# A change to a kernel

A Trainium2 kernel in raw Bass. Each change is traced through the code before it is run; then its result is given, and at the end why.

## The inputs

From the reference program:

~~~python
D_MODEL = 1024
BATCH = 1
SEQ = 256
DEPTH = 2
N_A_LAYERS = DEPTH // 2
N_B_LAYERS = DEPTH - N_A_LAYERS
RMS_EPS = 1e-6
RET_HEADS = 4
RET_QK_DIM = D_MODEL // RET_HEADS
RET_V_DIM = 2 * D_MODEL // RET_HEADS
RET_CHUNK = 128
RET_IN = 2 * RET_HEADS * RET_QK_DIM + 2 * RET_HEADS * RET_V_DIM
FFN_HIDDEN = ((8 * D_MODEL + 3 * 256 - 1) // (3 * 256)) * 256
NSA_HEADS = 16
NSA_GROUPS = 4
NSA_REP = NSA_HEADS // NSA_GROUPS
NSA_HEAD_DIM = 64
CMP_LEN = 32
CMP_STRIDE = 16
CMP_HIDDEN = 256
SEL_LEN = 64
SEL_TOPK = 16
WINDOW = 512
Q_BLOCK = 128
NSA_IN = NSA_HEADS * NSA_HEAD_DIM + 3 * NSA_HEADS
KV_SHARED_OUT = 6 * NSA_GROUPS * NSA_HEAD_DIM
REL_BUCKETS = 32
REL_MAX_DIST = 128
DEPTH_2 = 1
CTX_LEN = 256
GRID_W = 64
EPS = 1e-6
CHUNK = 128
A_GROUPS = 8
A_WIDTH = 1024
A_GROUP_DIM = A_WIDTH // A_GROUPS
N_HEADS = 16
N_KV_HEADS = 4
HEAD_DIM = 64
B_WIDTH = N_HEADS * HEAD_DIM
KV_WIDTH = N_KV_HEADS * HEAD_DIM
WINDOW_2 = 128
BLOCK = 128
ROPE_BASE = 10000.0
OFF_U = 0
def setup_inputs(seed=0):
    out = dict(first_inputs(seed))
    for name, value in second_inputs(seed + 1).items():
        if name != "x":
            out[name + "_2"] = value
    return out
def setup_inputs(seed=0):
    import zlib
    import numpy as np
    out = dict(_drawn_inputs(seed))
    spreads = {}
    factors = {'ctx_2': 8.0,
     'c_ctx_2': 8.0,
     'b_ada_2': 8.0,
     'norm1_g_2': 8.0,
     'b_merge_gate_2': 8.0,
     'gmlp_ln_g_2': 8.0,
     'gmlp_ln_b_2': 8.0,
     'b_spatial_2': 8.0,
     'attn_sink_2': 8.0,
     'w_proj_b_2': 5.398,
     'norm2_g_2': 8.0,
     'w_router_2': 3.566,
     'w_exp_gate_2': 3.777,
     'w_exp_up_2': 3.515,
     'w_exp_down_2': 3.51}
    for name, (base, spread) in spreads.items():
        noise = np.random.default_rng([zlib.crc32(name.encode()), seed]).standard_normal(out[name].shape)
        drawn = base * np.exp(spread * noise) if base else spread * noise
        out[name] = __import__('jax').numpy.asarray(drawn.astype(out[name].dtype))
    for name, factor in factors.items():
        out[name] = (out[name] * factor).astype(out[name].dtype)
    return out
~~~

## The kernel

This version passes the check below. Parts that the changes do not touch are left out, as marked.

~~~python
from contextlib import ExitStack
import numpy as np
import concourse.bass as bass
from concourse import mybir
F32 = mybir.dt.float32
F32R = mybir.dt.float32r
ALU = mybir.AluOpType
ACT = mybir.ActivationFunctionType
AX_X = mybir.AxisListType.X
P = 128
D = 1024
T = 256
# ... lines 13 to 29 left out
EXPERTS = 16
CAP = 2 * T // EXPERTS
# ... lines 32 to 35 left out
UNIT = 2048
RING = 6
EUNIT = 4096
E_UNITS = 12
E_LOADS = E_UNITS * 16
E_MEM = ("ring0", "ring1", "arena1", "late0", "late1", "arena0")
E_FIRST = [(5, 0), (2, 0), (2, 1), (0, 0), (0, 1), (1, 0), (1, 1), (3, 0), (3, 1), (4, 1), (4, 0), (5, 0), (2, 0), (2, 1)]
E_PLACE = E_FIRST + [((0, 1, 3, 4, 2)[(g // 2 - 7) % 5], g % 2) for g in range(len(E_FIRST), E_LOADS)]
E_EARLY = (2, 6, 1, 4, 0, 5, 3, 7, 8, 10, 9)
E_LATER = [(11, 1), (12, 1), (13, 1), (14, 2)] + [(g, 2) for g in range(16, E_LOADS - 2, 2)] + \
    [(E_LOADS - 2, 1), (E_LOADS - 1, 1)]
# ... lines 47 to 57 left out
E_TOLD, E_FREE = expert_counts()
# ... lines 59 to 114 left out
def program(nc, a, out):
    ctx = ExitStack()
    with ctx:
        def sb(name, shape, dtype=F32):
            return ctx.enter_context(nc.sbuf_tensor(name, shape, dtype))
        def sem(name):
            return ctx.enter_context(nc.semaphore(name))
        ring_and_tables = sb("dense_ring_and_tables", [P, 4 * EUNIT])
        ring_mem = ring_and_tables[:, 0:3 * EUNIT].rearrange("p (i n) -> p i n", i=3)
        ring_tail = ring_and_tables[:, 3 * EUNIT:4 * EUNIT]
# ... lines 125 to 127 left out
        with nc.sbuf_tensor("split_operands", [P, 3, EUNIT], F32R) as split_mem:
            pass
        late_and_tokens = sb("late_expert_slots_and_tokens", [P, 3 * EUNIT + 3 * DC * T])
        x_raw = split_mem[:, 2, :]
        f_hi, f_lo = f_split[:, 0], f_split[:, 1]
        ring = [ring_mem[:, i // 2, (i % 2) * UNIT:(i % 2) * UNIT + UNIT] for i in range(RING)]
        w_hi, w_lo = split_mem[:, 0:2, 0:UNIT], split_mem[:, 0:2, UNIT:2 * UNIT]
        x_hi = x_raw[:, 0:DC * T].rearrange("p (k t) -> p k t", k=DC)
        x_lo = x_raw[:, DC * T:2 * DC * T].rearrange("p (k t) -> p k t", k=DC)
        ada_rows = ring_tail[:, UNIT:UNIT + 512]
        cbias = ring_tail[:, UNIT + 512:UNIT + 1024].rearrange("p (h t n) -> p h t n", h=HEADS, t=2)
        vw_tok = ring_tail[:, UNIT + 1024:2 * UNIT].rearrange("p (k t) -> p k t", k=4)
        tokens = late_and_tokens[:, 3 * EUNIT:].rearrange("p (k t) -> p k t", t=T)
# ... lines 141 to 150 left out
        early = ring_tail[:, UNIT + 1024:2 * UNIT]
# ... lines 152 to 155 left out
        smalls = sb("small_weights", [P, 2 * HD + DC * EXPERTS])
# ... lines 157 to 215 left out
        ada_slots = [ring_tail[:, 0:UNIT], sq.rearrange("p k t -> p (k t)"), at(32, UNIT), at(40, UNIT)]
        ada_accs = [ring_tail[:, UNIT:2 * UNIT], ring_tail[:, 0:UNIT]]
# ... lines 218 to 241 left out
        wr_shifted = smalls[:, 0:DC * EXPERTS].rearrange("p (k e) -> p k e", k=DC)
# ... lines 243 to 261 left out
        expert_mem = [ring_and_tables[:, i * 2 * EUNIT:(i + 1) * 2 * EUNIT] for i in range(2)] + \
            [at(30, 2 * EUNIT)] + [late_and_tokens[:, i * 2 * EUNIT:(i + 1) * 2 * EUNIT] for i in range(2)] + [at(0, EUNIT)]
# ... lines 264 to 271 left out
        e_landed = [sem(f"expert_landed{i}") for i in range(2 * len(E_MEM) - 1)]
# ... lines 273 to 306 left out
        f_gate = sem("f_gate")
        f_sc = sem("f_sc")
        vn_ev = sem("vn_ev")
        kc_ev = sem("kc_ev")
        ada_landed = [sem("ada_landed0"), sem("ada_landed1")]
        ada_add = sem("ada_add")
        ada_ev = sem("ada_ev")
        ada_tr = sem("ada_summed_or_turned")
        ada_mod = sem("ada_mod")
        gains_set = sem("gains_set")
        qk_rot = sem("qk_rot")
        qk_done = sem("qk_done")
        v_ev = sem("v_ev")
        g_sc = sem("g_sc")
        g_ev = sem("g_ev")
        og_done = sem("og_done")
        sc_mm = sem("sc_mm")
        sc_ev = sem("sc_ev")
        o_mm = sem("o_mm")
        osq = sem("osq")
        oss = sem("oss")
        oroot = sem("oroot")
        on_ev = sem("on_ev")
        f_act = sem("f_act")
        f_hidden = sem("f_hidden")
        kv_ev = sem("kv_ev")
        shift_in = sem("shift_in")
        kd_in = sem("kd_in")
        blocks_set = sem("blocks_set")
        c_kvev = sem("c_kvev")
        nq_ev = sem("nq_ev")
        s_mm = sem("s_mm")
        s_add = sem("s_add")
        s_neg = sem("s_neg")
        s_exp = sem("s_exp")
        s_inv = sem("s_inv")
        s_fac = sem("s_fac")
        s_p = sem("s_p")
        s_tr = sem("s_tr")
        s_trev = sem("s_trev")
        cc_pe = sem("cmp_scores_then_turned")
        cc_dve = sem("cmp_added_less_max_scaled")
        cc_act = sem("cmp_exp_then_pT")
        s_pv = sem("s_pv")
        s_ov = sem("s_ov")
        ctx_in = sem("ctx_in")
        mod_scaled = sem("mod_scaled")
        ln_root = sem("ln_root")
        ln_in = sem("ln_in")
        va_ev = sem("va_ev")
        ln_seq = sem("ln_seq")
        ua_ev = sem("ua_ev")
        sp_mm = sem("sp_mm")
        sp_add = sem("sp_add")
        ya_done = sem("ya_done")
        qw_ev = sem("qw_ev")
        qp_mm = sem("qp_mm")
        q_sin = sem("q_sin")
        q_rot = sem("q_rot")
        vw_ev = sem("vw_ev")
        kd2_in = sem("kd2_in")
        gt_ev = sem("gt_ev")
        gt_sig = sem("gt_sig")
        pab_ev = sem("pab_ev")
        merged = sem("merged")
        x2_done = sem("x2_done")
        tok_mm = sem("tok_mm")
        rows_ev = sem("token_rows_ev")
        fold_mm = sem("fold_mm")
        wr_set = sem("wr_set")
        lgc_ev = sem("lgc_ev")
        part_mm = sem("part_mm")
        lgp_ev = sem("lgp_ev")
        ssp_ev = sem("ssp_ev")
        moe_root = sem("moe_root")
        fin_mm = sem("fin_mm")
        fin_root = sem("fin_root")
        fin_ev = sem("fin_ev")
        r_seq = sem("router_seq")
        r_exp = sem("router_exp")
        r_tr = sem("router_tr")
        r_pos = sem("router_pos")
        pick_set = sem("pick_set")
        xe_mm = sem("xe_mm")
        xe_ev = sem("xe_ev")
        cur_set = sem("cur_set")
        e_act = sem("e_act")
        e_hset = sem("e_hset")
        ep_tr = sem("ep_tr")
        ep_ev = sem("ep_ev")
        eh_tr = sem("eh_tr")
        eh_ev = sem("eh_ev")
        ed_ev = sem("ed_ev")
        moe_mm = sem("moe_mm")
        out_done = sem("out_done")
        block = ctx.enter_context(nc.Block())
        def col_src(w, n0):
            return w.rearrange("(k p) n -> p k n", p=P)[:, :, n0:n0 + 256] if isinstance(n0, int) else \
                w.rearrange("(k p) n -> p k n", p=P)[:, :, bass.ds(n0, 256)]
        def row_src(w, u):
            v = w.rearrange("(c p) n -> p c n", p=P)
            return v[:, 2 * u:2 * u + 2, :] if isinstance(u, int) else v[:, bass.ds(u * 2, 2), :]
        def slot8(U):
            return ring[U % RING].rearrange("p (k n) -> p k n", k=8)
        def slot4(U):
            return ring[U % RING].rearrange("p (k n) -> p k n", k=4)
        def half_src(w, n0, half):
            return w.rearrange("(k p) n -> p k n", p=P)[:, 4 * half:4 * half + 4, n0:n0 + 512]
        def slot2(U):
            return ring[U % RING].rearrange("p (c n) -> p c n", c=2)
        def xe(k):
            return xe_low[:, k, :] if k < 4 else xe_high[:, k - 4, :]
        def xe_place(j):
            part, k = divmod(j, 8)
            bank = ((6, 6, 7, 7, 5, 5, 6, 6), (6, 6, 7, 7, 6, 6, 7, 7))[part][k]
            return part, k, ps[:, bank, (k % 2) * T:(k % 2) * T + T]
        def eslot(g, n=1):
            i, half = E_PLACE[g]
            return expert_mem[i][:, half * EUNIT:(half + n) * EUNIT]
        def parts_of(U):
            b = SPLIT_NO[U] % 2
            return [w[:, b, :].rearrange("p (k n) -> p k n", k=8) for w in (w_hi, w_lo)]
        @block.sync
        def _(sp):
            def load(U, src, k, round_=0):
                dst = {8: slot8, 4: slot4, 2: slot2}[k](U) if k else ring[U % RING]
                V = U - RING
                if V in WHOLE:
                    sp.wait_ge(used, V + 1 + round_ * 6)
                elif V >= 0:
                    sp.wait_ge(lo_ready, 2 * SPLIT_NO[V] + 2 + round_ * 12)
                sp.dma_start(dst, src).then_inc(landed[U % RING], 16)
            w_in = a["ret_w_in"]
            order = [c for hd in range(4) for c in (hd, 4 + hd)] + list(range(8, 24))
            ada_v = a["w_ada_2"].rearrange("(k p) n -> p k n", p=P)
            first = col_src(w_in, 256 * order[0])
            for half in range(2):
                k = slice(4 * half, 4 * half + 4)
                sp.dma_start(h[:, k, :], a["x_rows"].rearrange("p (k t) -> p k t", k=DC)[:, k, :]).then_inc(x_in[half], 16)
# ... lines 446 to 452 stand in the diff
                    sp.wait_ge(ss_ready, 1)
                elif n == 8:
                    sp.wait_ge(xhi_ready, X_RO + 8)
                    sp.wait_ge(xlo_ready, X_RO + 8)
                if n % 8 >= 2:
                    sp.wait_ge(ada_add, n - 1)
                r = ADA_BLOCKS[b]
                sp.dma_start(ada_slots[2 * b + n % 2],
                             ada_v[:, k, UNIT * r:UNIT * r + UNIT]).then_inc(ada_landed[n % 2], 16)
            after = {9: 0, 10: 1, 13: 2, 16: 3, 18: 4, 19: 5, 20: 6, 21: 7}
            for u in range(1, 24):
                if 8 <= u < 16:
                    load(U_RET + u, half_src(w_in, 2 * D + 512 * ((u - 8) // 2), u % 2), 4)
                else:
                    load(U_RET + u, col_src(w_in, 256 * order[u]), 8)
                if u in after:
                    load_ada(after[u])
            for u in range(8):
                load(U_RO + u, row_src(a["ret_w_out"], u), 2)
            for u in range(3 * PAIRS):
                if u == 3 * PAIRS - 2:
                    load_ada(15)
                load(U_F0 + u, a["ffn_units0"][u], 0)
                if u % 3 == 0 and 9 <= u <= 27:
                    load_ada(8 + u // 3 - 3)
            def ffn(U0):
                w1, w2 = a["ffn_w_in1"], a["ffn_w_out1"]
                def gu(U, j, r=0):
                    load(U, col_src(w1, j * 256), 8, r)
                    load(U + 1, col_src(w1, j * 256 + HID), 8, r)
                gu(U0, 0)
                gu(U0 + 2, 1)
                load(U0 + 4, row_src(w2, 0), 2)
                with sp.Fori(0, (PAIRS - 3) // 2) as i:
                    for c in range(2):
                        gu(U0 + 5 + 3 * c, i * 2 + (2 + c), i)
                        load(U0 + 7 + 3 * c, row_src(w2, i * 2 + (1 + c)), 2, i)
                gu(U0 + 29, 10)
                load(U0 + 31, row_src(w2, 9), 2)
                load(U0 + 32, row_src(w2, 10), 2)
            for u, c in enumerate((0, 1, 2, 4, 3, 5)):
                load(U_KV + u, col_src(a["kv_w"], 256 * c), 8)
            for u in range(2):
                for kind, w in enumerate(("cmp_w1_k", "cmp_w1_v")):
                    load(U_W1 + 2 * u + kind, a[w].rearrange("(c p) n -> p c n", p=P)[:, 8 * u:8 * u + 8, :], 8)
            for u in range(4):
                load(U_NQ + u, col_src(a["nsa_w_in"], 256 * u), 8)
            for u in range(8):
                load(U_ADA + u, ada_v[:, u, 0:UNIT], 0)
            for u in range(4):
                load(U_NO + u, row_src(a["nsa_w_out"], u), 2)
            ffn(U_F1)
            for u, c in enumerate(IN2_ORDER):
                if u < 4:
                    load(U_IN2 + u, half_src(a["w_in_2"], D + 512 * (u // 2), u % 2), 4)
                else:
                    load(U_IN2 + u, col_src(a["w_in_2"], 256 * c), 8)
            for U0, w in ((U_PA, "w_proj_a_2"), (U_PB, "w_proj_b_2"), (U_WO, "w_out_2")):
                for u in range(4):
                    load(U0 + u, row_src(a[w], u), 2)
                if U0 == U_PB:
                    sp.wait_ge(s_mm, 2 * HEADS)
                    load_expert(2)
                    sp.wait_ge(s_pv, 2 * HEADS)
                    load_expert(6)
                    sp.wait_ge(xhi_ready, X_PA + 4)
                    sp.wait_ge(xlo_ready, X_PA + 4)
                    load_expert(1)
            sp.wait_ge(lo_ready, 2 * SPLIT_NO[U_PB + 3] + 2)
            load_expert(4)
            sp.wait_ge(merged, 4)
            load_expert(0)
            for g, U in ((5, U_WO + 1), (3, U_WO + 3)):
                sp.wait_ge(lo_ready, 2 * SPLIT_NO[U] + 2)
                load_expert(g)
            sp.wait_ge(used, U_END - 1)
            load_expert(7)
            sp.wait_ge(used, U_END)
            load_expert(8)
            load_expert(10)
            sp.wait_ge(tok_mm, 4)
            load_expert(9)
            for g, n in E_LATER:
                sp.wait_ge(e_used, E_FREE[g])
                load_expert(g, n)
            for t in range(2):
                sp.wait_ge(fin_ev, t + 1)
                sp.dma_start(out[t * P:t * P + P, :], o_tok[:, t, :]).then_inc(out_done, 16)
            sp.wait_ge(out_done, 32)
        def taken(eng, U, r=0):
            eng.wait_ge(used, r * 6 + (U + 1) if not isinstance(r, int) else U + 1)
        def split_hi(act, U, r=0):
# ... lines 545 to 548 left out
            for q in range(2):
                c = slice(q * UNIT // 2, (q + 1) * UNIT // 2)
                act.activation(w_hi[:, n % 2, c], ring[U % RING][:, c], ACT.Copy).then_inc(hi_ready, 1)
        def split_lo(dve, U, r=0):
            n = SPLIT_NO[U]
            for q in range(2):
                c = slice(q * UNIT // 2, (q + 1) * UNIT // 2)
# ... lines 556 to 559 left out
        def quarter_hi_split(act, U, i):
            c = slice(i * UNIT // 4, (i + 1) * UNIT // 4)
            act.activation(w_hi[:, SPLIT_NO[U] % 2, c], ring[U % RING][:, c],
                           ACT.Copy).then_inc((quarter_hi, hi_ready)[i % 2], 1)
        def quarter_lo_split(dve, n, i):
            U = JOINTS[n]
            s, c = SPLIT_NO[U], slice(i * UNIT // 4, (i + 1) * UNIT // 4)
# ... lines 567 to 575 left out
        def pair_lo(dve, x0, u, src):
            dve.wait_ge(xhi_ready, x0 + u + 1)
            c = slice(2 * (u % 4), 2 * (u % 4) + 2)
# ... lines 579 to 602 left out
        def head_parts(hd):
            return slice(64 * (hd % 2), 64 * (hd % 2) + 64), hd // 2, hd // (HEADS // GROUPS)
# ... lines 605 to 610 left out
        def _(pe):
            def take(U, r=0):
                pe.wait_ge(landed[U % RING], r * (96 // RING) + 16 * (U // RING + 1))
            def warm(n, bank, c0):
                for _ in range(n):
                    pe.matmul(ps[:, bank, c0:c0 + P], ones[:], ones[:], start=True, stop=True)
# ... lines 617 to 688 left out
            def row_T(U, x, banks, first, last, r=0, free=None):
# ... lines 690 to 692 left out
                for b in range(8):
                    if free and b % 2 == 0 and free[b // 2]:
                        pe.wait_ge(*free[b // 2])
                    for c in range(2):
                        for i, (w, v) in enumerate(((hi, x[0]), (hi, x[1]), (lo, x[0]))):
                            mm = pe.matmul(acc_chunk(banks, b), w[:, c, b * P:b * P + P], v[:, c, :],
                                           start=first and c == 0 and i == 0 and b % 2 == 0,
                                           stop=last and c == 1 and i == 2, skip_group_check=True)
                    if last and b in (1, 3, 5):
# ... lines 702 to 809 left out
            warm(10, 1, 0)
# ... lines 811 to 843 left out
            warm(14, 1, 0)
# ... lines 845 to 916 left out
            for kind in range(2):
                for c in range(2):
                    rows = slice(64 * kind, 64 * kind + 60)
# ... lines 920 to 931 left out
            for g in range(GROUPS):
                rows, o = slice(64 * (g % 2), 64 * (g % 2) + 64), 64 + HD * (g // 2)
# ... lines 934 to 949 left out
            def n_values(p):
# ... lines 951 to 956 left out
                for odd in range(2):
                    pp, ch, g = head_parts(2 * p + odd)
                    outs.append((odd, ps[pp, 6, 0:T], slice(g * HD, g * HD + HD), g))
# ... lines 960 to 966 left out
                rows = slice(32 * (p % 4), 32 * (p % 4) + 32)
# ... lines 968 to 1018 left out
            pe.matmul(ps[:, 7, 0:EXPERTS], ones[:], wr_sum, start=True, stop=False, skip_group_check=True)
# ... lines 1020 to 1178 left out
            for t in range(2):
                mm = pe.matmul(ps[:, 6, t * EXPERTS:(t + 1) * EXPERTS], lg_part[:, t * P:t * P + P], fold[:, 0:16],
# ... lines 1181 to 1185 left out
            for t in range(2):
                mm = pe.transpose(ps[0:EXPERTS, 5, t * P:t * P + P], aff[:, t, :], ident)
            mm.then_inc(r_tr, 1)
            warm(20, 6, 0)
            pe.wait_ge(r_seq, R_MASK)
            for t in range(2):
                mm = pe.transpose(ps[:, 7, t * EXPERTS:(t + 1) * EXPERTS], rank_work[0:EXPERTS, 1, t * P:t * P + P],
                                  ident[0:EXPERTS, 0:EXPERTS])
            mm.then_inc(r_tr, 1)
            warm(2, 6, 0)
            pe.wait_ge(r_seq, R_MASKT)
            m = [e_small[:, 1, t * EXPERTS:(t + 1) * EXPERTS] for t in range(2)]
            pe.matmul(ps[:, 4, 0:2 * EXPERTS], tab("tri"), e_small[:, 1, 0:2 * EXPERTS], start=True, stop=False,
                      skip_group_check=True)
            pe.matmul(ps[:, 4, EXPERTS:2 * EXPERTS], ones[:], m[0], start=False, stop=True,
                      skip_group_check=True).then_inc(r_pos, 1)
            warm(5, 6, 0)
            def gather(j):
                part, k, dst = xe_place(j)
                if j >= 8:
                    pe.wait_ge(pick_set, 2)
                if j >= 6:
                    pe.wait_ge(xe_ev, {6: 2, 8: 8, 10: 8, 12: 10, 14: 12}[j - j % 2])
                c = slice(2 * P * (k // 2) + k % 2, 2 * P * (k // 2 + 1), 2)
                for t in range(2):
                    mm = pe.matmul(dst, token_rows[t][:, c], pick[:, t, part * T:part * T + T],
                                   start=k % 2 == 0 and t == 0, stop=t == 1, skip_group_check=True)
                mm.then_inc(xe_mm, 1)
            def moe(n, told=None):
                pe.wait_ge(ed_ev, n)
                for t in range(2):
                    for half in range(2):
                        pp = slice(64 * half, 64 * half + 64)
                        mm = pe.matmul(ps[:, 2 * t + half, :], e_pT[pp, t * P:t * P + P], e_y[pp, :],
                                       start=False, stop=n == EXPERTS, skip_group_check=True)
                    if n == EXPERTS:
                        mm.then_inc(fin_mm, 1)
                if n < EXPERTS:
                    mm.then_inc(moe_mm, 1)
            def expert(e):
                first = e == 0
                def etake(w):
                    g = e * E_UNITS + w
                    i, loads = E_TOLD[g]
                    pe.wait_ge(e_landed[i], 16 * loads)
                if not first:
                    pe.wait_ge(e_act, e)
                for part, bank in ((0, 4), (1, 5)):
                    if part and not first:
                        moe(e)
                        pe.wait_ge(e_hset, e)
                    for q in range(4):
                        w = 4 * part + q
                        if first and part == 0:
                            pe.wait_ge(xe_ev, 2 * q + 2)
                        etake(w)
                        sl = eslot(e * E_UNITS + w).rearrange("p (c n) -> p c n", c=2)
                        for c in range(2):
                            k = 2 * q + c
                            for j in range(4):
                                mm = pe.matmul(ps[32 * j:32 * j + 32, bank, :], xe(k)[:, e * CAP:(e + 1) * CAP],
                                               sl[:, c, 512 * j:512 * j + 512], start=k == 0, stop=k == 7)
                        mm.then_inc(e_used, 1)
                        if first and w in GATHERS:
                            for j in GATHERS[w]:
                                gather(j)
                if not first:
                    pe.wait_ge(eh_ev, e)
                else:
                    pe.wait_ge(xe_ev, 16)
                pe.wait_ge(cur_set, e + 1)
                for t in range(2):
                    mm = pe.transpose(ps[:, 7, t * P:t * P + P], pcur[:, t, :, :].rearrange("p r s -> p (r s)"),
                                      ident)
                mm.then_inc(ep_tr, 1)
                pe.wait_ge(e_hset, e + 1)
                pe.wait_ge(ep_ev, e + 1)
                for m in range(4):
                    mm = pe.transpose(ps[:, 7, m * P:m * P + P], e_hid[:, m::4], ident)
                mm.then_inc(eh_tr, 1)
                pe.wait_ge(eh_ev, e + 1)
# ... lines 1267 to 1277 stand in the diff
                                           e_hidT[:, m * P + 32 * (w - 8):m * P + 32 * (w - 8) + 32],
                                           sl[:, m, 512 * half:512 * half + 512],
                                           start=w == 8 and m < 2, stop=w == 11 and m >= 2)
                    mm.then_inc(e_used, 1)
            pe.wait_ge(pick_set, 1)
            pe.wait_ge(rows_ev, 4)
            for j in range(4):
# ... lines 1285 to 1291 stand in the diff
            act.dma_start(cols[:], a["cols"]).then_inc(cols_in, 16)
            firsts = [(tabs[:], a["tabs"])]
            assert len(firsts) * 16 == FIRST_IN
            def squares(n, src, ready=None):
                for q in range(4):
                    if ready:
                        act.wait_ge(*ready(q))
                    act.activation(sq[:, 2 * q:2 * q + 2, :], src(q), ACT.Square).then_inc(sq_ready, 1)
            def roots(n):
                act.wait_ge(ss_ready, n + 1)
                if n:
                    act.wait_ge(rs_ready, n)
                act.activation(root[:], ps[:, SUM_BANK[n], 0:T], ACT.Sqrt, scale=1.0 / D,
                               bias=EPS).then_inc(root_ready, 1)
            def of_h(q):
                return h[:, 2 * q:2 * q + 2, :]
            def tokens_hi(posted, name):
                for k in range(DC):
                    act.wait_ge(h_ready, POST[posted] + k + 1)
                    act.activation(x_hi[:, k, :], h[:, k, :], ACT.Copy, scale=col(name, k)).then_inc(xhi_ready, 1)
                    if k % 2:
                        act.activation(sq[:, k - 1:k + 1, :], h[:, k - 1:k + 1, :], ACT.Square).then_inc(sq_ready, 1)
            act.wait_ge(cols_in, 16)
            act.wait_ge(constants_set, 2)
            for r, name in enumerate(("c", "c_ctx")):
                ins = act.activation(cs[:, :, r], col(name), ACT.Silu)
            ins.then_inc(constants_set, 1)
            for half in range(2):
                act.wait_ge(x_in[half], 16)
                for k in range(4 * half, 4 * half + 4):
                    act.activation(x_hi[:, k, :], h[:, k, :], ACT.Copy, scale=col("mix_pre0", k)).then_inc(xhi_ready, 1)
                act.wait_ge((half_landed, landed[0])[half], 16)
                c = slice(half * UNIT // 2, (half + 1) * UNIT // 2)
                act.activation(w_hi[:, 0, c], ring[0][:, c], ACT.Copy).then_inc(hi_ready, 1)
            for dst, src in firsts:
                act.dma_start(dst, src).then_inc(first_in, 16)
            squares(N_PRE0, of_h)
            split_hi(act, U_RET + 1)
            roots(N_PRE0)
            act.dma_start(decay, a["decay"].rearrange("p (h j) -> p h j", h=RET_HEADS)).then_inc(decay_in, 16)
            def ada_rows_out(i, bank):
                if i < 2:
                    act.wait_ge(ada_tr, 2 * i + 1)
                else:
                    taken(act, U_ADA + 7)
                act.activation(ada_rows, ps[:, bank, :], ACT.Copy).then_inc(ada_ev, 1)
            for u in range(2, 10):
                split_hi(act, U_RET + u)
            act.wait_ge(rt_ev, 1)
            for u in range(8):
                taken(act, U_RET + 8 + u)
                if u % 2:
                    for t in range(2):
                        act.activation(v_r[:, t, 512 * (u // 2):512 * (u // 2) + 512],
                                       ps[:, ((2, 3), (5, 7))[u // 2 % 2][t], :], ACT.Copy,
                                       scale=rs_tok[:, t:t + 1]).then_inc(v_ev, 1)
                split_hi(act, U_RET + 10 + u)
            def g_out(u):
                act.wait_ge(g_sc, u + 1)
                act.activation(gs[u % 4], gs[u % 4], ACT.Silu).then_inc(g_ev, 1)
            def o_squares(hd):
                act.wait_ge(o_mm, hd + 1)
                if hd:
                    act.wait_ge(oss, hd)
                else:
                    act.wait_ge(ada_add, 8)
                act.activation(sq[:, 0:4, :], ps[:, 2:4, :].rearrange("p b (c t) -> p (b c) t", c=2),
                               ACT.Square).then_inc(osq, 1)
            def o_root(hd):
                act.wait_ge(oss, hd + 1)
                act.activation(root[:], ps[:, 4, 0:T], ACT.Sqrt, scale=1.0 / RET_V, bias=EPS).then_inc(oroot, 1)
            for hd in range(RET_HEADS - 1):
                g_out(2 * hd)
                split_hi(act, U_RET + 18 + 2 * hd)
                o_squares(hd)
                g_out(2 * hd + 1)
                split_hi(act, U_RET + 19 + 2 * hd)
                o_root(hd)
                if hd == 0:
                    ada_rows_out(0, 6)
# ... lines 1372 to 1389 left out
            def post(n, last, U):
# ... lines 1391 to 1394 left out
                for q in range(4):
                    if q < 3:
                        act.wait_ge(acc_done, TOLD[n] + q + 1)
                    else:
                        taken(act, last)
# ... lines 1400 to 1467 left out
            for u in (1, 3):
                act.wait_ge(kv_ev, u + 1)
                for half in range(2):
                    for odd in range(2):
                        hp, op = slice(64 * half, 64 * half + 64), slice(64 * odd, 64 * odd + 64)
# ... lines 1473 to 1501 left out
            for kind in range(2):
                rows = slice(64 * kind, 64 * kind + 60)
# ... lines 1504 to 1595 left out
            for u in range(4):
# ... lines 1597 to 1601 left out
                if u == 2:
                    act.wait_ge(q_rot, 1)
                    act.wait_ge(kc_ev, 1)
                    for half in range(2):
                        for odd in range(2):
                            hp, op = slice(64 * half, 64 * half + 64), slice(64 * odd, 64 * odd + 64)
# ... lines 1608 to 1685 left out
            for b in range(4):
                t, c = b // 2, slice((b % 2) * 512, (b % 2) * 512 + 512)
# ... lines 1688 to 1690 left out
            def expert(e):
                first = e == 0
                act.wait_ge(e_used, e * E_UNITS + 4)
# ... lines 1694 to 1700 left out
            for e in range(EXPERTS):
                expert(e)
            act.activation(table_of[:], ones[:, 0:1], ACT.Sqrt)
            act.wait_ge(eh_tr, EXPERTS)
# ... lines 1705 to 1712 left out
        def _(dve):
# ... lines 1714 to 1774 left out
            for half in range(2):
# ... lines 1776 to 1778 left out
                c = slice(half * UNIT // 2, (half + 1) * UNIT // 2)
# ... lines 1780 to 1968 left out
            def cmp_kv():
                dve.wait_ge(cmp_mm, 3)
                dve.wait_ge(c_kvev, 1)
                for r in range(2):
                    rows = slice(64 * r, 64 * r + 64)
# ... lines 1974 to 2061 left out
            by_k = [v.unsqueeze(2).to_broadcast([P, DC, EXPERTS]) for v in (mod[:, 0, 24:32], gain[:, 2, :])]
            dve.tensor_tensor(wr_shifted, w_router, by_k[0], ALU.mult).then_inc(wr_set, 1)
            dve.tensor_tensor(wr_gained[:, :, 0:EXPERTS], w_router, by_k[1], ALU.mult)
# ... lines 2065 to 2250 left out
            for t in range(2):
                ins = dve.scalar_tensor_tensor(out=lg[:, t, :], in0=ps[:, 6, t * EXPERTS:(t + 1) * EXPERTS],
# ... lines 2253 to 2259 left out
            step(dve.tensor_tensor(aff, aff, s[:, 6:8].unsqueeze(2).to_broadcast([P, 2, EXPERTS]), ALU.mult))
            assert seq[0] == R_AFF
            dve.wait_ge(r_tr, 1)
            work = rank_work[0:EXPERTS, 0, :]
            shares = ps[0:EXPERTS, 5, 0:T]
            top = e_small[0:EXPERTS, 0, 32:40]
# ... lines 2266 to 2269 left out
            step(dve.tensor_tensor(rank_work[0:EXPERTS, 1, :], work, shares, ALU.is_lt))
# ... lines 2271 to 2280 left out
            half = EXPERTS // 2
            def picks(part):
                e = slice(part * half, part * half + half)
# ... lines 2284 to 2297 left out
            dve.tensor_tensor(by_slot(wpick), by_slot(pick), aff.unsqueeze(3).to_broadcast([P, 2, EXPERTS, CAP]),
# ... lines 2299 to 2301 left out
            def expert(e):
                first = e == 0
                dve.wait_ge(e_act, e + 1)
                dve.wait_ge(e_used, e * E_UNITS + 8)
# ... lines 2306 to 2309 left out
                if not first:
                    dve.wait_ge(e_used, e * E_UNITS)
                dve.tensor_copy(e_hidT, ps[:, 7, :]).then_inc(eh_ev, 1)
                dve.wait_ge(e_used, e * E_UNITS + 12)
                dve.wait_ge(*((moe_mm, e) if e else (turned_out, 64)))
                dve.tensor_tensor(e_y, ps[:, 6, :], g2h, ALU.mult).then_inc(ed_ev, 1)
            for e in range(EXPERTS):
# ... lines 2317 to 2326 left out
        def _(pool):
# ... lines 2328 to 2382 left out
            for e in range(1, EXPERTS):
# ... lines 2384 to 2395 left out
def shape_tables():
# ... lines 2397 to 2405 left out
    fold = np.concatenate([np.tile(np.eye(2 * EXPERTS)[:, :EXPERTS], (4, 1)), np.tile(np.eye(32)[:, 0:1], (4, 2))], axis=1)
# ... lines 2407 to 2424 left out
def kernel(**inputs):
# ... lines 2426 to 2432 left out
    def expert_units():
        weights = [x[n][0].reshape(EXPERTS, 2, 2, P, EUNIT) for n in ("w_exp_gate_2", "w_exp_up_2", "w_exp_down_2")]
        return np.stack(weights, axis=1).transpose(0, 1, 2, 4, 3, 5).reshape(E_LOADS // 2, P, 2 * EUNIT)
# ... lines 2436 to 2491 left out
~~~

## The check

Each version is built for the chip and then run in the instruction-level simulator with its race detector on. The run must end, and the outputs must be finite and agree with the reference within bounds. A version can fail by a data race, a semaphore race, a deadlock, NaN or inf, wrong values, a read of memory that it has not written, or a refusal by the build. The simulator fills memory that was never written with NaN and refuses most reads of bytes that still belong to an earlier tile.

## Change 1, to the kernel above

~~~diff
--- before.py
+++ after.py
@@ -446,7 +446,11 @@
                 sp.dma_start(slot8(U_RET)[:, k, :], first[:, k, :]).then_inc((half_landed, landed[0])[half], 16)
             def load_expert(g, n=1):
                 src = a["experts"][g // 2, :, g % 2 * EUNIT:(g % 2 + n) * EUNIT]
-                sp.dma_start(eslot(g, n), src).then_inc(e_landed[E_TOLD[g][0]], 16)
+                if g < E_LOADS - 1:
+                    sp.dma_start(eslot(g, n), src).then_inc(e_landed[E_TOLD[g][0]], 16)
+                else:
+                    for c in (slice(0, UNIT), slice(UNIT, EUNIT)):
+                        sp.dma_start(eslot(g)[:, c], src[:, c]).then_inc(e_landed[E_TOLD[g][0]], 16)
             def load_ada(n):
                 b, k = divmod(n, 8)
                 if n == 1:
@@ -1267,11 +1271,14 @@
                 if not first:
                     pe.wait_ge(ed_ev, e)
                 for w in range(8, 12):
-                    if e == EXPERTS - 1 and w > 8:
-                        warm(8, 5, 0)
+                    last = e * E_UNITS + w == E_LOADS - 1
+                    if last:
+                        warm(10, 5, 0)
                     etake(w)
                     sl = eslot(e * E_UNITS + w).rearrange("p (c n) -> p c n", c=4)
                     for m in range(4):
+                        if last and m == 2:
+                            pe.wait_ge(e_landed[E_TOLD[E_LOADS - 1][0]], 16 * E_TOLD[E_LOADS - 1][1] + 16)
                         for half in range(2):
                             g = 2 * half + m % 2
                             mm = pe.matmul(ps[32 * g:32 * g + 32, 6, :],
@@ -1285,7 +1292,7 @@
                 gather(j)
             for e in range(EXPERTS):
                 expert(e)
-            warm(3, 5, 0)
+            warm(2, 5, 0)
             moe(EXPERTS)
         @block.scalar
         def _(act):
~~~

### Trace

1. Hunks in order.
 - `load_expert`: for `g == E_LOADS - 1` (191) the single DMA becomes two, columns 0:2048 and 2048:4096 of the slot. Both are issued from sync, and both add 16 to `e_landed[E_TOLD[191][0]]`.
 - `expert(e)` on the tensor queue: `warm(8, 5, 0)` before w = 9, 10, 11 of the last expert becomes `warm(10, 5, 0)` before w = 11 only. A new wait on the same `e_landed` semaphore, 16 higher, stands before m = 2.
 - Tail: `warm(3, 5, 0)` becomes `warm(2, 5, 0)`.

2. Shapes of the split load. `src = a["experts"][95, :, 4096:8192]` is [128, 4096]. `eslot(191)` uses `E_PLACE[191]`: (191 // 2 - 7) % 5 = 88 % 5 = 3, so memory index 4, half 1. The destination is columns 4096:8192 of `late1`, 4096 fp32 wide. The slices 0:2048 and 2048:4096 are disjoint, cover it all and match their sources. Each DMA keeps 128 partitions and contiguous rows. Nothing is out of bounds, and the bytes written are those of the single DMA.

3. Which half each matmul reads. `sl` is "p (c n) -> p c n" with c = 4, so n = 1024. m = 0 reads columns 0:1024 and m = 1 reads 1024:2048, both from the first DMA. m = 2 reads 2048:3072 and m = 3 reads 3072:4096, both from the second. The new wait at `m == 2` stands on the proper boundary.

4. Is the slot free before both writes? `E_LATER` ends with (190, 1), (191, 1), and each waits on `e_used >= E_FREE[g]` before `load_expert`. The previous occupant of (4, 1) is pair 90, so load 181. The definition of `expert_counts` is left out, but the one wait precedes both DMAs as it preceded the single one, and the footprint is the same. The split adds no write-after-read hazard.

5. Counts. Let i, L = `E_TOLD[191]`. Before the change, the load of 191 brought the semaphore from 16(L-1) to 16L, which `etake(11)` awaits. After the change the sum reaches 16(L-1) + 32 = 16L + 16. `etake(11)` still waits for 16L, and the new wait asks for 16 * L + 16. Both values are reachable. No later load exists to be shifted by the extra 16, as 191 is the last entry of `E_LATER`.

6. Could it deadlock? The sync queue issues both pieces without a wait between them, and neither needs w = 11 to have run. When the tensor queue arrives at w = 11, `e_used` has had 15 * 12 + 11 = 191 increments, more than any earlier load's release can need. The final `mm.then_inc(e_used, 1)` is still one per w. The waits can all be met.

7. Does `etake(11)` prove that the first piece landed? The two DMAs are issued back to back:
 `for c in (slice(0, UNIT), slice(UNIT, EUNIT)):`
 `sp.dma_start(eslot(g)[:, c], src[:, c]).then_inc(e_landed[...], 16)`
 No semaphore wait separates them, so both are in flight together. The Trainium skill, in "DMA: Bandwidth & Descriptors", says that a DMA's 16 is made of +1 writes from up to 16 SDMA engines that finish independently. It adds that two in-flight DMAs sharing one semaphore let a wait for the first pass on early increments of the second. With 128 partitions, k = 16 on each piece.
 Take 16(L-1) at the start. Engines 0 to 14 finish piece A and add 15, and engine 0 then finishes piece B and adds 1. The value is 16L while engine 15's share of A has not landed. `pe.wait_ge(e_landed[i], 16 * loads)` passes, and the m = 0 and m = 1 matmuls may read partitions of columns 0:2048 still being written.

8. Does anything else order piece A before those matmuls? Between `etake(11)` and m = 0 there is only the `sl` view. `warm(10, 5, 0)` before it is tensor work that takes time but proves nothing. Issue from one queue gives no order either: the same skill page states that completion is not FIFO per issuing engine, and that only the completion semaphore orders. The later wait for 16L + 16 is sound, since it needs every increment of both pieces, but it guards only m = 2 and 3.

9. How do other split loads here compare? The opening weights go in two halves with `(half_landed, landed[0])[half]`, and `x_in[half]` likewise: one semaphore per half, each awaited at its own full count. `out_done` gets 16 from each of two DMAs but is awaited only at 32, the complete sum. `ada_landed[n % 2]` is reused, but `load_ada` waits on `ada_add` before reuse when `n % 8 >= 2`. None of these printed places waits for an intermediate total while two DMAs on the semaphore are outstanding. The new wait pair is of a different kind: the intermediate wait can be met by different sets of increments.

10. Is the neighbour 190 involved? It goes to (4, 0) with n = 1. Which semaphore index it takes is left out, but E_TOLD already separated it from 191 or accounted for it, and the fault in step 7 does not depend on it.

11. Warm matmuls. `warm` writes `ps[:, 5, 0:128]`. Bank 5 held expert 15's up product, whose last consumer posts `e_hset`; the tensor queue has passed `pe.wait_ge(e_hset, e + 1)` before the w loop. No later printed read uses bank 5: `moe(EXPERTS)` writes banks 0 to 3, and the down product is in bank 6. Removing the warms at w = 9 and 10 takes away no wait or increment, because `warm` has neither.

12. Accumulation in bank 6. `start=w == 8 and m < 2` and `stop=w == 11 and m >= 2` are unchanged, and the inserted wait between m = 1 and m = 2 changes no order among matmuls. `ed_ev` after the loop still follows `e_used >= 192`. The arithmetic stays correct when the data has landed.

13. Weighing. Shapes, counts, slot release, bank use and progress all close. What stays open is the wait for 16L in `etake(11)`: two unordered DMAs post to one semaphore and a wait for the midpoint is satisfiable by a mixture. This ambiguity is in the program on every schedule, while the stale read it permits needs a particular one. The forecast is that the race detector reports the semaphore before any wrong value or data race appears; the residual chance of a pass is that same-queue DMAs are accepted as ordered.

Verdict before the run: it fails with a semaphore race (chance of passing: 12 in 100).

### Result

The version failed with a semaphore race.

~~~text
SemaphoreRace: PE (I-9171) waits for semaphore $122 expert_landed9 >= 32, which can be met by SP (I-624) (incremented it to 32) and also by SP (I-625) (incremented it to 48): on hardware the wait may pass after either.
~~~

## Trying a fix

Step 7 found it. On `expert_landed9`, with L = 2, PE awaits 16L = 32, while SP's two pieces, I-624 and I-625, can each supply counted increments. Piece B needs a separate count; `out_done` is idle then, and reusing it adds no semaphore to a long list.

~~~diff
--- before.py
+++ after.py
@@ -450,6 +450,6 @@
                     sp.dma_start(eslot(g, n), src).then_inc(e_landed[E_TOLD[g][0]], 16)
                 else:
-                    for c in (slice(0, UNIT), slice(UNIT, EUNIT)):
-                        sp.dma_start(eslot(g)[:, c], src[:, c]).then_inc(e_landed[E_TOLD[g][0]], 16)
+                    for c, done in ((slice(0, UNIT), e_landed[E_TOLD[g][0]]), (slice(UNIT, EUNIT), out_done)):
+                        sp.dma_start(eslot(g)[:, c], src[:, c]).then_inc(done, 16)
             def load_ada(n):
                 b, k = divmod(n, 8)
@@ -543,5 +543,5 @@
                 sp.wait_ge(fin_ev, t + 1)
                 sp.dma_start(out[t * P:t * P + P, :], o_tok[:, t, :]).then_inc(out_done, 16)
-            sp.wait_ge(out_done, 32)
+            sp.wait_ge(out_done, 48)
         def taken(eng, U, r=0):
             eng.wait_ge(used, r * 6 + (U + 1) if not isinstance(r, int) else U + 1)
@@ -1279,5 +1279,5 @@
                     for m in range(4):
                         if last and m == 2:
-                            pe.wait_ge(e_landed[E_TOLD[E_LOADS - 1][0]], 16 * E_TOLD[E_LOADS - 1][1] + 16)
+                            pe.wait_ge(out_done, 16)
                         for half in range(2):
                             g = 2 * half + m % 2
~~~

Piece A alone now brings `expert_landed9` to 32, and piece B alone brings `out_done` to 16. The two output DMAs follow `fin_ev`, which likely follows `fin_mm` and so PE's wait for 16; their increments cannot meet it early. The final 48 counts all three DMAs. The risk is a left-out use of `out_done`, but the old final wait for 32 matched exactly the two printed stores, so that is unlikely. Chance of passing: 92 in 100.

The patched version passed the check.

The run confirms that the checker accepts `out_done` in this second role; it was not run on a chip. The patch cures the fault: each piece now has its own count, while the split and the early start on m = 0 and m = 1 stay. It gives up no overlap; `out_done` merely serves both the load and the stores. That `fin_ev` follows `fin_mm` was a guess at left-out lines. No run tested the warm-up hunks alone.

## Why change 1 failed

A partial count names a piece only if no other increments can help to make it up. The rule comes from the message, and the Trainium skill's DMA page gives the reason: engines finish independently, so early increments of piece B can stand in for missing ones of piece A. Before the change the single DMA of load 191 alone took the semaphore from 16 to 32. By that page a chip could be harmed too: the m = 0 and m = 1 matmuls may read stale partitions of columns 0:2048. That was not run.

The trace in hindsight. The forecast before the first run was right, and step 7 decided it. Step 9's assurance about `ada_landed` rested on left-out waits, and its `ada_add` guard does not cover n % 8 below 2; the pass shows only that the checker accepts that place. Step 10 left the semaphore of load 190 open, and the message names only the two pieces of 191. Steps 4 and 6 leaned on the unprinted `expert_counts`; the pass of the patched version bears out in the simulator that slot release and progress hold with the warm-ups as changed.

To carry over. When one DMA is split so that a consumer can start on the first piece, check whether the pieces in flight share a semaphore and whether any wait asks for less than their full sum. Such a partial wait does not identify which piece landed, unless the increments that it does not count are ordered after the wait or after the increments that it counts. A wait for the full sum may share one semaphore, as the old wait on `out_done` for 32 did.
